# A change to a kernel

A Trainium2 kernel in raw Bass. Each change is traced through the code before it is run; then its result is given, and at the end why.

## The inputs

From the reference program:

~~~python
D_MODEL = 1024
BATCH = 1
SEQ = 128
DEPTH = 2
DEC_BATCH = 1
DEC_SEQ = 512
PAST_LEN = 256
GRID_W = 64
N_HEADS = 8
KV_HEADS = 2
HEAD_DIM = 64
Q_GROUP = N_HEADS // KV_HEADS
WINDOW = 128
BLOCK = 128
ROPE_THETA = 10000.0
R_HEADS = 8
R_HEAD = 64
RW = R_HEADS * R_HEAD
LORA_W = 64
LORA_A = 64
LORA_G = 128
ATT_Q = N_HEADS * HEAD_DIM
ATT_KV = KV_HEADS * HEAD_DIM
D_IN = ATT_Q + 2 * ATT_KV + 3 * RW
MIX_W = ATT_Q + RW
D_FF = 2816
N_EXPERTS = 8
TOP_K = 2
D_FF_EXPERT = 1408
N_DENSE = (DEPTH + 1) // 2
N_MOE = DEPTH // 2
NORM_EPS = 1e-6
GN_EPS = 64e-5
NEG_INF = -1e30
kernel_name = 'hybrid_dit_rwkv7_swa_prefix_step'
_drawn_inputs = setup_inputs
def setup_inputs(seed: int = 0) -> dict:
    key = jax.random.key(seed)
    ks = iter(jax.random.split(key, 48))
    def nrm(shape, scale):
        return jax.random.normal(next(ks), shape, jnp.float32) * scale
    D = D_MODEL
    return {
        'x_prompt': nrm((BATCH, SEQ, D), 1.0),
        'x_sample': nrm((DEC_BATCH, DEC_SEQ, D), 1.0),
        'cache_k': nrm((DEC_BATCH, DEPTH, PAST_LEN, KV_HEADS, HEAD_DIM), 1.0),
        'cache_v': nrm((DEC_BATCH, DEPTH, PAST_LEN, KV_HEADS, HEAD_DIM), 1.0),
        'state_rwkv': nrm((DEC_BATCH, DEPTH, 2, R_HEADS, R_HEAD, R_HEAD), 0.5),
        'c': nrm((DEC_BATCH, D), 1.0),
        'c_ctx': nrm((D,), 1.0),
        'w_mod': nrm((DEPTH, D, 6 * D), 0.5 * D ** -0.5),
        'b_mod': nrm((DEPTH, 6 * D), 0.02),
        'g_pre_mix': 1.0 + nrm((DEPTH, D), 0.1),
        'g_post_mix': 1.0 + nrm((DEPTH, D), 0.1),
        'g_pre_ffn': 1.0 + nrm((DEPTH, D), 0.1),
        'g_post_ffn': 1.0 + nrm((DEPTH, D), 0.1),
        'w_in': nrm((DEPTH, D, D_IN), D ** -0.5),
        'mu_shift': 0.5 + nrm((DEPTH, 3 * RW), 0.1),
        'w_o': nrm((DEPTH, MIX_W, D), MIX_W ** -0.5),
        'attn_sink': nrm((DEPTH, N_HEADS), 0.5),
        'rw_w0': -0.5 + nrm((DEPTH, 2, RW), 0.5),
        'rw_w1': nrm((DEPTH, 2, D, LORA_W), D ** -0.5),
        'rw_w2': nrm((DEPTH, 2, LORA_W, RW), 0.1 * LORA_W ** -0.5),
        'rw_a0': nrm((DEPTH, 2, RW), 0.5),
        'rw_a1': nrm((DEPTH, 2, D, LORA_A), D ** -0.5),
        'rw_a2': nrm((DEPTH, 2, LORA_A, RW), 0.5 * LORA_A ** -0.5),
        'rw_g1': nrm((DEPTH, D, LORA_G), D ** -0.5),
        'rw_g2': nrm((DEPTH, LORA_G, RW), LORA_G ** -0.5),
        'rw_k_k': 0.85 + nrm((DEPTH, RW), 0.05),
        'rw_k_a': 1.0 + nrm((DEPTH, RW), 0.05),
        'rw_r_k': nrm((DEPTH, R_HEADS, R_HEAD), 0.1),
        'rw_ln_g': 1.0 + nrm((DEPTH, RW), 0.1),
        'rw_ln_b': nrm((DEPTH, RW), 0.02),
        'ffn_w1': nrm((N_DENSE, D, D_FF), D ** -0.5),
        'ffn_w3': nrm((N_DENSE, D, D_FF), D ** -0.5),
        'ffn_w2': nrm((N_DENSE, D_FF, D), D_FF ** -0.5),
        'moe_router': nrm((N_MOE, D, N_EXPERTS), D ** -0.5),
        'moe_w1': nrm((N_MOE, N_EXPERTS, D, D_FF_EXPERT), D ** -0.5),
        'moe_w3': nrm((N_MOE, N_EXPERTS, D, D_FF_EXPERT), D ** -0.5),
        'moe_w2': nrm((N_MOE, N_EXPERTS, D_FF_EXPERT, D), D_FF_EXPERT ** -0.5),
    }
def setup_inputs(seed=0):
    import zlib
    import numpy as np
    out = dict(_drawn_inputs(seed))
    spreads = {}
    factors = {'attn_sink': 28.2, 'rw_w1': 2.679, 'rw_w2': 3.21, 'rw_ln_b': 3.372}
    for name, (base, spread) in spreads.items():
        noise = np.random.default_rng([zlib.crc32(name.encode()), seed]).standard_normal(out[name].shape)
        drawn = base * np.exp(spread * noise) if base else spread * noise
        out[name] = __import__('jax').numpy.asarray(drawn.astype(out[name].dtype))
    for name, factor in factors.items():
        out[name] = (out[name] * factor).astype(out[name].dtype)
    return out
~~~

## The kernel

This version passes the check below. Parts that the changes do not touch are left out, as marked.

~~~python
from contextlib import ExitStack
import numpy as np
import concourse.bass as bass
from concourse import mybir
ALU = mybir.AluOpType
ACT = mybir.ActivationFunctionType
AX = mybir.AxisListType
F32 = mybir.dt.float32
F32R = mybir.dt.float32r
I32 = mybir.dt.int32
BF16 = mybir.dt.bfloat16
P = 128
D = 1024
KC = D // P
# ... lines 15 to 17 left out
NT = T // P
DEPTH = 2
PAST = 256
NH, KVH, HD = 8, 2, 64
# ... lines 22 to 31 left out
NE = 8
DFE = 1408
FT = DFF // P
FE = DFE // P
CAP = 256
RANK_CAP = [256, 240, 208, 192, 176, 160, 144, 128]
RANK_AT = [0, 1, 2, 3, 4, 5, 6, 7]
CAPS = [RANK_CAP[r] for r in RANK_AT]
# ... lines 40 to 48 left out
WO_B = 8
DENSE_B = 3 * FT
EXP_B = 3 * FE
# ... lines 52 to 56 left out
WO_AT = [4 * MOD_MID + PROJ_B, PROJ_AT[1] + PROJ_B + 4 * (2 * MOD_G - MOD_MID)]
FFN_AT = [WO_AT[0] + WO_B, WO_AT[1] + WO_B]
N_BLOCKS = FFN_AT[1] + NE * EXP_B
MOE_FIRST = N_BLOCKS - NE * EXP_B
# ... lines 61 to 78 left out
def constants():
# ... lines 80 to 86 left out
    for ch in range(P):
# ... lines 88 to 103 left out
    ch = i % HD
# ... lines 105 to 138 left out
        self.name, self.sem, self.count, self.last = name, sem, {}, None
    def sig(self, what):
        self.count[what] = self.count.get(what, 0) + 1
        self.last = (self.sem[what], self.count[what])
        return self.sem[what], 1
# ... lines 144 to 149 left out
def build(nc, blocks, x_all, small, cond, sinkrows, router, low2, cache_k, cache_v, state, consts,
          y_all, new_k, new_v, new_state, h_rows, y_rows, h_plain):
    ctx = ExitStack()
    with ctx:
# ... lines 154 to 180 left out
        ps = ctx.enter_context(nc.psum_tensor("ps", [P, 8, 512], F32))
        sem = {n: ctx.enter_context(nc.semaphore(n)) for n in SEMS}
# ... lines 183 to 300 left out
        w_ffn = take_r("w_ffn", 3 * D, b=3, d=D)
# ... lines 302 to 322 left out
        key, rank, pos, cap_e, eid, over_e, y_base = (take(NE) for _ in range(7))
# ... lines 324 to 330 left out
        htok = take(NT * D, i=NT, d=D)
        cursor[0] = 0
        htok_lo = take_r("htok_lo", NT * D, i=NT, d=D)
# ... lines 334 to 337 left out
        hg0 = take_r("hg0", 2 * KC * CAP, h=2, c=KC, s=CAP)
# ... lines 339 to 341 left out
        ge_hi = take_r("ge_hi", 2 * CAP, f=2, s=CAP)
        ge_lo = take_r("ge_lo", 2 * CAP, f=2, s=CAP)
        SEL_AT = cursor[0]
        sel = take_r("sel", NT * CAP, i=NT, s=CAP)
        selT = take_r("selT", 2 * T, s=2, t=T)
        sel_f = take(NT * CAP, i=NT, s=CAP)
# ... lines 348 to 351 left out
        htok_hi = take_r("htok_hi", NT * D, i=NT, d=D)
        cursor[0] = MIX_END
        hg1 = take_r("hg1", 2 * KC * CAP, h=2, c=KC, s=CAP)
        cursor[0] = ATT_AT
        htok_lo0 = take_r("htok_lo0", NT * D, i=NT, d=D)
        cursor[0] = FFN_END
        sel0 = take_r("sel0", NT * CAP, i=NT, s=CAP)
# ... lines 359 to 368 left out
        def hg(k):
            return hg1 if k < NE and k % 2 else hg0
        def slots(k):
            return CAPS[k] if k < NE else CAP
        def tiles(k):
            return [(s, min(P, slots(k) - P * s)) for s in range((slots(k) + P - 1) // P)]
# ... lines 375 to 382 left out
            return 4 + (2 * f + w) % 3
        def up_at(f, w):
# ... lines 385 to 390 stand in the diff
            return ps[:, bank, 0:2 * n].rearrange("p (h n) -> p n h", h=2)
        u_sum, v_sum = ftmp[:, 0, CAP:2 * CAP], ftmp[:, 1, CAP:2 * CAP]
# ... lines 393 to 398 left out
        flag_i = sb("flag_i", [1, 16], I32)
# ... lines 400 to 413 left out
        def mm_split(nc, dst, w_hi, w_lo, m_hi, m_lo, start, stop):
            nc.tensor.matmul(dst, w_hi, m_hi, start=start, stop=False)
            nc.tensor.matmul(dst, w_hi, m_lo, start=False, stop=False)
            return nc.tensor.matmul(dst, w_lo, m_hi, start=False, stop=stop)
        def mm640_split(nc, n, w_hi, w_lo, h_hi, h_lo, start, stop):
            for h in range(2):
                sl = slice(320 * h, 320 * h + 320)
                mm = mm_split(nc, pair_r(n)[:, sl], w_hi, w_lo, h_hi[:, sl], h_lo[:, sl], start, stop)
# ... lines 422 to 425 left out
        def MOE_SP(sp):
            def body():
                sp.wait_ge(sem["post_tmp"], post_before(3) + NT)
                sp.dma_start(htok[:, :, :], h_plain.rearrange("(i p) d -> p i d", p=P)).then_inc(sem["h_back"], 16)
                for m in range(2 * NE * EXP_B):
                    n = N_BLOCKS + m
                    sp.wait_ge(sem["block_used"], n - RING + 1)
                    sp.dma_start(ring[:, n % RING, :], blocks[MOE_FIRST + m % (NE * EXP_B)]).then_inc(ring_sem[n % RING], 16)
            with_flag(sp, flag_of(sp), body)
        def flag_of(eng):
            eng.wait_ge(sem["rt_rank"], 3)
            return eng.value_load(flag_i[0:1, 0:1], min_val=0, max_val=T + CAP)
        def with_flag(eng, r, body):
            with eng.If(r > CAP):
# ... lines 440 to 535 left out
        def decay_slots(u):
            return slice(0, 2) if u % 2 == 0 else slice(1, 3)
# ... lines 538 to 561 left out
        X_FFN = [2 * KC, 5 * KC]
# ... lines 563 to 572 left out
        def ffn_high(n):
            m, last = n - FFN_AT[0], n - FFN_AT[0] - DENSE_B + 3
# ... lines 575 to 578 left out
            return w_ffn[:, n % 3, :]
        def ff_blocks(g):
            return FFN_AT[0] + 3 * FF_GROUPS[g][0]
# ... lines 582 to 587 left out
        def norm_cols(g):
            return (slice(CTX, T), slice(512, 1024)) if g else (slice(0, CTX), slice(384, 512))
# ... lines 590 to 593 left out
        def _(sp):
            sp.dma_start(con[:, :], consts).then_inc(sem["consts_in"], 16)
            sp.dma_start(par[:, :], small).then_inc(sem["cond_in"], 16)
            sp.dma_start(condT[:, :, :], cond).then_inc(sem["cond_in"], 16)
            sp.dma_start(sink[:, :], sinkrows).then_inc(sem["cond_in"], 16)
            sp.dma_start(rout[:, :, :], router).then_inc(sem["cond_in"], 16)
            expert = []
# ... lines 601 to 607 stand in the diff
                    sp.dma_start(ring[:, n % RING, :], blocks[n]).then_inc(ring_sem[n % RING], 16)
                else:
                    p, c = divmod(n - MOE_FIRST, EXP_B)
                    sp.dma_start(ring[:, n % RING, :], blocks[bass.ds(expert[p] * EXP_B + (MOE_FIRST + c), 1)].rearrange("n p d -> p (n d)")).then_inc(ring_sem[n % RING], 16)
                if n == 3:
                    sp.dma_start(x[:, :, :], x_all.rearrange("(i p) d -> p i d", p=P)).then_inc(sem["x_in"], 16)
            MOE_SP(sp)
        @block.tensor
        def _(pe):
# ... lines 617 to 639 left out
            def mod_block(q, bank):
                b = blk()
                for j in range(2):
                    kc = 2 * q + j
                    t = kc % 4
                    mm = nc.tensor.matmul(ps[32 * t:32 * t + 32, bank, :], cond32[:, kc, :], b[:, j * 512:(j + 1) * 512], start=kc < 4, stop=kc >= 4)
                mm.then_inc(sem["block_used"], 1)
                used[0] += 1
            def mod_turn(m, bank):
                pe.wait_ge(sem["mod_row"], m + 1)
                for j in range(4):
                    mm = nc.tensor.matmul(ps[:, bank, 2 * j:2 * j + 2], modrow[:, j * P:(j + 1) * P], C("turn"), start=True, stop=True)
# ... lines 652 to 674 left out
            def norm_into(k, first, w_h, hi):
                for kc in range(KC + 2):
# ... lines 677 to 679 left out
                    if j >= 0:
                        if j == 0:
                            w_l = first_split()
                        pe.wait_ge(sem["x_lo"], first + j + 1)
# ... lines 684 to 1101 left out
            def wo_first(l, i, fc):
                if i == 0:
                    pe.wait_ge(sem["x_lo"], X_FFN[l] - WO_B + fc + 1)
# ... lines 1105 to 1217 left out
            def ff_last(g, f0, f1):
                first, n = used[0], (f1 - f0) // 2
                held = [(ffn_high(first + d), ring_lo[:, (first + d) % RING, :]) for d in range(2 * n)]
                for i in range(NT):
                    tok = slice(i * P, (i + 1) * P)
                    def part(h, f):
                        w_h, w_l = held[n * h + (f - f0) // 2]
                        half = slice(f % 2 * 512, (f % 2 + 1) * 512)
# ... lines 1226 to 1245 left out
            def route_phase():
# ... lines 1247 to 1259 left out
                nc.tensor.matmul(ps[:, 1, 0:NT * NE], C("before"), msk.rearrange("p i e -> p (i e)"), start=True, stop=False, skip_group_check=True)
                for j in range(NT):
                    n = NT - j
                    mm = nc.tensor.matmul(ps[:, 1, (j + 1) * NE:(NT + 1) * NE].rearrange("p (n e) -> p n e", e=NE), C("ones"),
                                          msk[:, j, :].unsqueeze(1).broadcast_to([P, n, NE]), start=False, stop=j == NT - 1, skip_group_check=True)
                mm.then_inc(sem["rt_cum"], 1)
                tokens(4)
            def logits(first):
                pe.wait_ge(sem["rt_w"], 1)
                for kc in range(first, first + 4):
                    pe.wait_ge(sem["norm_ev_act"], KC * 3 + kc + 1)
                    pe.wait_ge(sem["norm_ev_dve"], KC * 3 + kc + 1)
                    r = slice(32 * (kc - first), 32 * (kc - first) + 32)
# ... lines 1273 to 1276 left out
            def tokens(i):
                if i >= 3:
                    pe.wait_ge(sem["htok_ev"], i - 2)
# ... lines 1280 to 1298 stand in the diff
                    pe.wait_ge(sem["selt_ev"], turns_before(n) + 1)
                for i in range(NT):
                    mm = nc.tensor.transpose(pair640(3 if n else 1)[:, i * P:(i + 1) * P], sel_f[:, i, s * P:(s + 1) * P], ident)
                mm.then_inc(sem["selt_tr"], 1)
            def up(k, f):
                m, n = hg(k), slots(k)
                for w in range(2):
                    if 2 * f + w >= 3:
                        pe.wait_ge(sem["up_ev"], up_before(k, f, w) - 2)
# ... lines 1308 to 1313 stand in the diff
                    done(mm)
            def down(k, g):
                pe.wait_ge(sem["eh_lo"], hidden_before(k) + g + 1)
                w_h, w_l = split_blk(w_ffn)
                for s, rows in tiles(k):
                    r = slice(s * P, s * P + rows)
                    for h in range(2):
                        half = slice(h * 512, (h + 1) * 512)
# ... lines 1322 to 1324 left out
            def combine(n):
                for i in range(NT):
# ... lines 1327 to 1329 left out
                    for h in range(2):
# ... lines 1331 to 1335 left out
                        for s in range(2 if n else LAST_TILES):
                            half = slice(h * 512, (h + 1) * 512)
                            w = selT[:, s, i * P:(i + 1) * P]
                            nc.tensor.matmul(ps[:, 6 + m % 2, :], w, ye_hi[:, s, half], start=s == 0, stop=False)
                            mm = nc.tensor.matmul(ps[:, 6 + m % 2, :], w, ye_lo[:, s, half], start=False, stop=s == (1 if n else LAST_TILES - 1))
# ... lines 1341 to 1348 stand in the diff
                    if f >= 1:
                        if f == 1 and e >= 1:
# ... lines 1351 to 1353 left out
                    if kc is not None:
                        if kc == 0:
                            pe.wait_ge(sem["hg_in"], 16 * (e + 1))
                        else:
                            pe.wait_ge(sem["gat_lo"], KC * (e + 1) + kc)
                        for s, _ in tiles(e + 1):
                            mm = nc.tensor.transpose(ps[:, 7, s * P:(s + 1) * P], gt[:, s, kc * P:(kc + 1) * P], ident)
                        mm.then_inc(sem["gat_mm"], 1)
                    if e == NE - 1 and 8 <= f < 8 + LAST_TILES:
                        pe.wait_ge(sem["sel_dve"], 2)
# ... lines 1364 to 1367 left out
            def moe_pass(k, n):
                gather(k, n)
# ... lines 1370 to 1373 left out
                pe.wait_ge(sem["gat_lo"], KC * (k + 1))
# ... lines 1375 to 1405 left out
        def _(act):
# ... lines 1407 to 1416 left out
            def w_hi(high, n):
                slots = high.shape[1]
                act.wait_ge(ring_sem[n % RING], 16 * (n // RING + 1))
                act.wait_ge(sem["block_used"], n - slots + 1)
                A(high[:, n % slots, :], ring[:, n % RING, :], ACT.Copy).then_inc(*E.sig("w_hi"))
            def mod_row(m, bank):
# ... lines 1423 to 1425 left out
                A(modrow[:, :], ps[:, bank, :], ACT.Copy).then_inc(*E.sig("mod_row"))
# ... lines 1427 to 1659 left out
            def wo_weight(l, fc):
                n = WO_AT[l] + fc
                act.wait_ge(ring_sem[n % RING], 16 * (n // RING + 1))
                A(w_wo[:, fc, :], ring[:, n % RING, :], ACT.Copy).then_inc(*E.sig("w_hi"))
# ... lines 1664 to 1705 left out
            def wo_phase(l):
# ... lines 1707 to 1730 left out
                if l == 0:
# ... lines 1732 to 1734 left out
                    w_first_hi(FFN_AT[0] + 1)
# ... lines 1736 to 1739 left out
            def w_first_hi(n):
                act.wait_ge(ring_sem[n % RING], 16 * (n // RING + 1))
                act.wait_ge(sem["block_used"], n - 1)
                A(ffn_high(n), ring[:, n % RING, :], ACT.Copy).then_inc(*E.sig("w_hi"))
# ... lines 1744 to 1753 left out
            def dense_phase(l):
                first = FFN_AT[l]
# ... lines 1756 to 1773 left out
                for i in range(NT):
                    for h in range(2):
                        half = slice(h * 512, (h + 1) * 512)
# ... lines 1777 to 1785 left out
            def ff_w_hi(n):
                act.wait_ge(ring_sem[n % RING], 16 * (n // RING + 1))
                act.wait_ge(sem["block_used"], min(n - 2, FFN_AT[0] + DENSE_B - 6))
                A(ffn_high(n), ring[:, n % RING, :], ACT.Copy).then_inc(*E.sig("w_hi"))
            def route_phase():
                act.wait_ge(sem["rt_lg"], 1)
                A(logit_rows, pair640(0), ACT.Copy).then_inc(*E.sig("rt_row"))
                for i in range(NT):
                    act.wait_ge(sem["htok_tr"], i + 1)
# ... lines 1795 to 1801 stand in the diff
                    A(gate[:, j, :], lg[:, j, :], ACT.Exp, bias=rstat[:, j:j + 1]).then_inc(*E.sig("rt_exp"))
# ... lines 1803 to 1811 stand in the diff
            def hidden(k, f, more):
                first, n = FFN_AT[1] + k * EXP_B, slots(k)
                w_hi(w_ffn, first + up_at(f, 0) + 3)
# ... lines 1815 to 1818 left out
                if more or f < FE - 1:
                    w_hi(w_ffn, first + up_at(f, 1) + 3)
                act.wait_ge(sem["eh_g"], hidden_before(k) + f + 1)
                A(ge_hi[:, f % 2, 0:n], v_sum[:, 0:n], ACT.Copy).then_inc(*E.sig("eh_hi"))
                if f >= 1 and (more or f < FE - 1):
                    w_hi(w_ffn, first + up_at(f, 1) + 4)
# ... lines 1825 to 1836 stand in the diff
                        fin_diags(4 * (f - 2), 4 * (f - 1))
                first = FFN_AT[1] + e * EXP_B
                act.wait_ge(sem["block_used"], first + EXP_B)
                if e < NE - 1:
# ... lines 1841 to 1845 left out
                    w_hi(w_ffn, first + EXP_B + 2)
# ... lines 1847 to 1849 left out
                for n in range(2 * n_tiles):
                    A(ye_hi[:, n // 2, (n % 2) * 512:(n % 2 + 1) * 512], ps[:, n, :], ACT.Copy).then_inc(*E.sig("ey_ev"))
# ... lines 1852 to 1858 stand in the diff
                    hidden(k, f, k not in LAST_PASS)
                act.wait_ge(sem["block_used"], first + EXP_B)
                out_hi(2)
                if k not in LAST_PASS:
                    w_hi(w_ffn, first + EXP_B + 2)
            for l in range(DEPTH):
# ... lines 1865 to 1878 left out
                else:
# ... lines 1880 to 1885 left out
                    def body():
                        next_phase()
                        act.wait_ge(sem["h_back"], 16)
                        for n in range(3):
                            w_hi(w_ffn, N_BLOCKS + n)
# ... lines 1891 to 1897 left out
        def _(dve):
# ... lines 1899 to 1910 left out
            def w_lo(high, n):
                split[0] += 1
                dve.wait_ge(sem["w_hi"], split[0])
                dve.wait_ge(ring_sem[n % RING], 16 * (n // RING + 1))
                V.tensor_tensor(ring_lo[:, n % RING, :], ring[:, n % RING, :], high[:, n % high.shape[1], :], ALU.subtract).then_inc(*E.sig("w_lo"))
            def x_lo(low, x_f, high):
                x_split[0] += 1
                dve.wait_ge(sem["x_hi"], x_split[0])
                V.tensor_tensor(low, x_f, high, ALU.subtract).then_inc(*E.sig("x_lo"))
            def mod_bias(m, bank):
# ... lines 1921 to 1938 left out
                    V.scalar_tensor_tensor(tiny[:, 16:32], tiny[:, 0:16], 1.0, cf, ALU.add, ALU.mult).then_inc(*E.sig("dve_step"))
# ... lines 1940 to 1988 left out
                        V.tensor_tensor(sh[:, 0:CTX], pr[:, 0:128], pr[:, 2:130], ALU.add).then_inc(*E.sig("dve_step"))
                        V.tensor_tensor(sh[:, CTX:T], pr[:, 129:641], pr[:, 131:643], ALU.add).then_inc(*E.sig("dve_step"))
# ... lines 1991 to 2005 left out
                V.tensor_tensor(stat(t, 4), stat(t, 2), stat(t, 3), ALU.add).then_inc(*E.sig("dve_step"))
# ... lines 2007 to 2021 left out
            def att_phase(l):
                sinks = sink[:, l * NH:(l + 1) * NH].rearrange("p (g c) -> p c g", g=2)
                for t in range(N_ATT + 4):
                    if 2 <= t < N_ATT + 2:
                        divide(l, t - 2)
                    if t < N_ATT:
                        dve.wait_ge(sem["at_s"], l * N_ATT + t + 1)
                        V.tensor_reduce(by_tile(stat(t, 4)) if t < N_CTXU else stat(t, 4), scores_of(t), AX.X, ALU.max).then_inc(*E.sig("dve_step"))
                        dve.wait_ge(*E.own_last())
                        V.tensor_tensor(by_tile(stat(t, 1)), by_tile(stat(t, 4)), sinks[:, query_tiles(t), :], ALU.max).then_inc(*E.sig("dve_step"))
                        dve.wait_ge(*E.own_last())
                        V.tensor_scalar(stat(t, 0), stat(t, 1), -1.0, None, ALU.mult).then_inc(*E.sig("dve_step"))
                        V.tensor_tensor(by_tile(stat(t, 1)), sinks[:, query_tiles(t), :], by_tile(stat(t, 1)), ALU.subtract).then_inc(*E.sig("at_max"))
# ... lines 2035 to 2050 left out
                V.tensor_scalar(t.bitcast(I32), v.bitcast(I32), 1, None, ALU.logical_shift_right).then_inc(*E.sig("dve_step"))
                dve.wait_ge(*E.own_last())
                V.tensor_scalar(r.bitcast(I32), t.bitcast(I32), -1.0, float(0x5F3759DF), ALU.mult, ALU.add).then_inc(*E.sig("dve_step"))
                for k in range(4):
                    dve.wait_ge(*E.own_last())
                    V.scalar_tensor_tensor(t, r, -0.5, r, ALU.mult, ALU.mult).then_inc(*E.sig("dve_step"))
                    dve.wait_ge(*E.own_last())
                    V.tensor_tensor(t, t, v, ALU.mult).then_inc(*E.sig("dve_step"))
# ... lines 2059 to 2079 left out
                V.tensor_tensor(by_head(at_dst[:, t, :, :]), src[:, :, :, w, :], spread5(C(up), len(tiles)), ALU.mult).then_inc(*E.sig("dve_step"))
# ... lines 2081 to 2176 left out
                    V.scalar_tensor_tensor(b_dec[:, :], kdt[:, :], 1.0, kk, ALU.add, ALU.mult).then_inc(*E.sig("dve_step"))
# ... lines 2178 to 2202 left out
            def wo_weight(l, fc):
                n = WO_AT[l] + fc
                split[0] += 1
                dve.wait_ge(sem["w_hi"], split[0])
                dve.wait_ge(ring_sem[n % RING], 16 * (n // RING + 1))
                V.tensor_tensor(ring_lo[:, n % RING, :], ring[:, n % RING, :], w_wo[:, fc, :], ALU.subtract).then_inc(*E.sig("w_lo"))
            def gn_center(l, c, src):
                y = oT[:, 4 + c, :]
                dve.wait_ge(sem["gn_mean_mm"], l * NPAIR + c + 1)
                V.tensor_tensor(y, y, pair640(src), ALU.subtract).then_inc(*E.sig("gn_cent"))
# ... lines 2213 to 2268 left out
                V.tensor_scalar(pstat[:, i:i + 1], pstat[:, i:i + 1], 1.0 / D, NORM_EPS, ALU.mult, ALU.add).then_inc(*E.sig("dve_step"))
# ... lines 2270 to 2281 left out
                V.tensor_scalar(nstat[:, i:i + 1], nstat[:, i:i + 1], 1.0 / D, NORM_EPS, ALU.mult, ALU.add).then_inc(*E.sig("dve_step"))
# ... lines 2283 to 2288 left out
            def wo_phase(l):
# ... lines 2290 to 2297 left out
                if l == 0:
                    for n in (FFN_AT[0], FFN_AT[0] + 1):
                        split[0] += 1
                        dve.wait_ge(sem["w_hi"], split[0])
                        dve.wait_ge(ring_sem[n % RING], 16 * (n // RING + 1))
                        V.tensor_tensor(ring_lo[:, n % RING, :], ring[:, n % RING, :], ffn_high(n), ALU.subtract).then_inc(*E.sig("w_lo"))
# ... lines 2304 to 2307 left out
            def dense_phase(l):
                first = FFN_AT[l]
                ff_w_lo(first + 2)
                for g, (f0, f1) in enumerate(FF_GROUPS):
                    last = g == len(FF_GROUPS) - 1
                    for f in range(f0, f1):
                        n = ff_blocks(g) + 2 * (f - f0)
                        dve.wait_ge(sem["eh_th"], f + 1)
                        V.scalar_tensor_tensor(ftmp[:, f % 2, :], ftmp[:, f % 2, :], 1.0, pair_r(ff_pair(g, f, 0)), ALU.add, ALU.mult).then_inc(*E.sig("dve_step"))
# ... lines 2317 to 2320 left out
                        V.tensor_tensor(g_lo[:, f - f0, :], g_f[:, f - f0, :], g_hi[:, f - f0, :], ALU.subtract).then_inc(*E.sig("eh_lo"))
# ... lines 2322 to 2336 left out
                for i in range(NT):
                    vec = ff_vec[:, min(i, 1), :]
                    for h in range(2):
                        half = slice(h * 512, (h + 1) * 512)
# ... lines 2341 to 2350 left out
            def ff_w_lo(n):
                split[0] += 1
                dve.wait_ge(sem["w_hi"], split[0])
                dve.wait_ge(ring_sem[n % RING], 16 * (n // RING + 1))
                V.tensor_tensor(ring_lo[:, n % RING, :], ring[:, n % RING, :], ffn_high(n), ALU.subtract).then_inc(*E.sig("w_lo"))
            def sum_half(g, h, used):
                dve.wait_ge(sem["block_used"], used)
                half = slice(h * 512, (h + 1) * 512)
# ... lines 2359 to 2364 left out
            def route_phase():
                dve.wait_ge(sem["rt_mm"], 1)
                V.tensor_copy(lg, ps[:, 0, 0:40].rearrange("p (i e) -> p i e", i=NT)).then_inc(*E.sig("dve_step"))
# ... lines 2368 to 2371 left out
                V.tensor_scalar(rstat[:, 0:5], m8[:, :, 0], -1.0, None, ALU.mult).then_inc(*E.sig("dve_step"))
                V.tensor_tensor(msk, lg, m8[:, :, 1:2].broadcast_to([P, NT, NE]), ALU.is_ge).then_inc(*E.sig("rt_max"))
                for i in range(2):
                    x_lo(htok_lo0[:, i, :], htok[:, i, :], htok_hi[:, i, :])
                dve.wait_ge(sem["rt_cum"], 1)
                V.scalar_tensor_tensor(rk, ps[:, 1, 0:40].rearrange("p (i e) -> p i e", i=NT), 1.0, msk, ALU.add, ALU.mult).then_inc(*E.sig("dve_step"))
                V.scalar_tensor_tensor(key, ps[:, 1, 40:48], float(NE), C("iota")[:, 0:NE], ALU.mult, ALU.subtract).then_inc(*E.sig("dve_step"))
                dve.wait_ge(*E.own_last())
                V.tensor_tensor(above, key.unsqueeze(1).broadcast_to([P, NE, NE]), key.unsqueeze(2).broadcast_to([P, NE, NE]), ALU.is_gt).then_inc(*E.sig("dve_step"))
                V.tensor_scalar(rk, rk, -1.0, None, ALU.add).then_inc(*E.sig("rt_rank"))
                dve.wait_ge(*E.own_last_of("dve_step"))
                V.tensor_reduce(rank, above, AX.X, ALU.add).then_inc(*E.sig("dve_step"))
# ... lines 2384 to 2391 left out
                V.tensor_reduce(eid, ptmp[:, 0].rearrange("p e q -> p q e"), AX.X, ALU.add).then_inc(*E.sig("dve_step"))
                V.tensor_reduce(rstat[:, 20:25], mtmp, AX.X, ALU.add).then_inc(*E.sig("dve_step"))
# ... lines 2394 to 2402 stand in the diff
                V.tensor_reduce(y_base, ptmp[:, 1], AX.X, ALU.add).then_inc(*E.sig("dve_step"))
                V.tensor_reduce(rstat[:, 16:17], over_e, AX.X, ALU.max).then_inc(*E.sig("dve_step"))
# ... lines 2405 to 2412 stand in the diff
                V.scalar_tensor_tensor(dst, ranks, 1.0, place[:, :, p].unsqueeze(1).broadcast_to([P, NT, NE]), ALU.add, ALU.mult).then_inc(*E.sig("dve_step"))
            def gates():
                dve.wait_ge(sem["rt_exp"], NT)
                V.tensor_tensor(gate, gate, msk, ALU.mult).then_inc(*E.sig("dve_step"))
                dve.wait_ge(*E.own_last())
                V.tensor_reduce(rstat[:, 5:10], gate, AX.X, ALU.add).then_inc(*E.sig("dve_step"))
# ... lines 2419 to 2426 left out
                V.scalar_tensor_tensor(posn, pos.unsqueeze(1).broadcast_to(wide), float(ROWS), rk, ALU.mult, ALU.add).then_inc(*E.sig("dve_step"))
                dve.wait_ge(*E.own_last())
                V.scalar_tensor_tensor(posn, posn, 1.0, msk, ALU.add, ALU.mult).then_inc(*E.sig("dve_step"))
                dve.wait_ge(*E.own_last())
                V.tensor_reduce(pick[:, 1, :], posn, AX.X, ALU.max).then_inc(*E.sig("dve_step"))
                V.tensor_scalar(posm, posn, -1.0, float(2 * NE * ROWS), ALU.mult, ALU.add).then_inc(*E.sig("dve_step"))
                dve.wait_ge(*E.own_last())
                V.tensor_tensor(posm, posm, msk, ALU.mult).then_inc(*E.sig("dve_step"))
                dve.wait_ge(*E.own_last())
                V.tensor_reduce(pick[:, 0, :], posm, AX.X, ALU.max).then_inc(*E.sig("dve_step"))
                dve.wait_ge(*E.own_last())
                V.tensor_scalar(pick[:, 0, :], pick[:, 0, :], -1.0, float(2 * NE * ROWS), ALU.mult, ALU.add).then_inc(*E.sig("dve_step"))
                dve.wait_ge(*E.own_last())
                V.tensor_scalar(send_i, pick, -1.0, None, ALU.add).then_inc(*E.sig("ix_ev"))
            def weights():
# ... lines 2442 to 2444 left out
                V.tensor_tensor(posm, gate, place[:, :, NE - 1].unsqueeze(1).broadcast_to(wide), ALU.mult).then_inc(*E.sig("dve_step"))
                V.tensor_tensor(main, rk, cap_e.unsqueeze(1).broadcast_to(wide), ALU.is_lt).then_inc(*E.sig("dve_step"))
                dve.wait_ge(*E.own_last())
                V.tensor_reduce(last_rk, mtmp, AX.X, ALU.add).then_inc(*E.sig("dve_step"))
                V.tensor_reduce(last_gate, posm, AX.X, ALU.add).then_inc(*E.sig("dve_step"))
                V.tensor_tensor(main, main, msk, ALU.mult).then_inc(*E.sig("dve_step"))
                V.tensor_tensor(yrow, rk, y_base.unsqueeze(1).broadcast_to(wide), ALU.add).then_inc(*E.sig("dve_step"))
                dve.wait_ge(*E.own_last())
                V.scalar_tensor_tensor(main, pos.unsqueeze(1).broadcast_to(wide), float(NE - 1), main, ALU.is_lt, ALU.mult).then_inc(*E.sig("dve_step"))
                dve.wait_ge(*E.own_last())
                for w in range(2):
                    V.tensor_tensor(posm, posn, pick[:, w, :].unsqueeze(2).broadcast_to(wide), ALU.is_equal).then_inc(*E.sig("dve_step"))
                    dve.wait_ge(*E.own_last())
                    V.tensor_tensor(posm, posm, main, ALU.mult).then_inc(*E.sig("dve_step"))
                    dve.wait_ge(*E.own_last())
                    V.tensor_tensor(mtmp, posm, gate, ALU.mult).then_inc(*E.sig("dve_step"))
                    V.tensor_tensor(posm, posm, yrow, ALU.mult).then_inc(*E.sig("dve_step"))
                    dve.wait_ge(*E.own_last())
                    V.tensor_reduce(wgt[:, w, :], mtmp, AX.X, ALU.add).then_inc(*E.sig("dve_step"))
# ... lines 2464 to 2467 left out
            def moe_start(low):
                for i in range(NT):
                    x_lo(low[:, i, :], htok[:, i, :], htok_hi[:, i, :])
            def select(k, n, e, base):
                dve.wait_ge(sem["gat_mm"], KC * k)
# ... lines 2473 to 2475 left out
                for i in range(NT):
                    V.tensor_scalar(sel[:, i, :], C("iota"), rstat[:, 20 + i:21 + i], None, ALU.is_equal).then_inc(*E.sig("dve_step"))
                for i in range(NT):
                    ins = V.tensor_scalar(sel_f[:, i, :], C("iota"), rstat[:, 20 + i:21 + i], None, ALU.is_equal)
                    ins.then_inc(*E.sig("sel_dve" if i == NT - 1 else "dve_step"))
            def select_last():
                dve.wait_ge(sem["gat_mm"], NE * KC)
# ... lines 2483 to 2492 stand in the diff
                dve.wait_ge(sem["block_used"], first + up_at(f, 0) + 1)
                V.tensor_reduce(u, summed(up_bank(f, 0), n), AX.X, ALU.add).then_inc(*E.sig("up_ev"))
                w_lo(w_ffn, first + up_at(f, 0) + 3)
# ... lines 2496 to 2503 left out
                if more or f < FE - 1:
                    w_lo(w_ffn, first + up_at(f, 1) + 3)
                dve.wait_ge(sem["eh_hi"], hidden_before(k) + f + 1)
                dve.wait_ge(sem["eh_g"], hidden_before(k) + f + 1)
                V.tensor_tensor(ge_lo[:, f % 2, 0:n], v, ge_hi[:, f % 2, 0:n], ALU.subtract).then_inc(*E.sig("eh_lo"))
                if f >= 1 and (more or f < FE - 1):
                    w_lo(w_ffn, first + up_at(f, 1) + 4)
            def out_lo(n):
                for m in range(4 if n else 2 * LAST_TILES):
                    dve.wait_ge(sem["ey_ev"], out_before(n) + m + 1)
                    half = slice((m % 2) * 512, (m % 2 + 1) * 512)
                    V.tensor_tensor(ye_lo[:, m // 2, half], ps[:, m, :], ye_hi[:, m // 2, half], ALU.subtract).then_inc(*E.sig("ey_lo"))
# ... lines 2516 to 2528 left out
                V.scalar_tensor_tensor(fo[:, i, :], yback[:, i % 2, 1, :], wgt[:, 1, i:i + 1], fo[:, i, :], ALU.mult, ALU.add).then_inc(*E.sig("back_ev"))
            def moe_expert(e):
# ... lines 2531 to 2537 stand in the diff
                for f in range(FE):
# ... lines 2539 to 2545 stand in the diff
                        select_last()
                    if e == NE - 1 and 4 <= f < 4 + NT:
                        take_back(f - 4)
                if e < NE - 1:
                    w_lo(w_ffn, first + EXP_B + 2)
# ... lines 2551 to 2553 left out
            def moe_pass(k, n):
# ... lines 2555 to 2561 stand in the diff
                        select(k + 1, n + 1, (k + 1) % NE, CAP * ((k + 1) // NE - 1))
                out_lo(n)
                combine(n, e)
                if k not in LAST_PASS:
                    w_lo(w_ffn, first + EXP_B + 2)
            for l in range(DEPTH):
# ... lines 2568 to 2577 left out
                else:
# ... lines 2579 to 2583 left out
                    def body():
                        next_phase()
                        for n in range(3):
                            w_lo(w_ffn, N_BLOCKS + n)
                        V.tensor_tensor(rk, rk, cap_e.unsqueeze(1).broadcast_to([P, NT, NE]), ALU.subtract).then_inc(*E.sig("dve_step"))
                        dve.wait_ge(*E.own_last())
                        select(NE, 1, 0, 0)
                        moe_start(htok_lo)
# ... lines 2592 to 2599 left out
        def _(pool):
# ... lines 2601 to 2622 left out
            def moe_rows():
                pool.wait_ge(sem["ix_ev"], 1)
                for i in range(NT):
                    pool.wait_ge(sem["htok_ev"], i + 1)
# ... lines 2627 to 2629 left out
                pool.dma_start(h_plain.rearrange("(i p) d -> p i d", p=P), htok[:, :, :]).then_inc(sem["h_out"], 16)
                pool.wait_ge(sem["sent"], 16 * 2 * NT)
                def fetch(e):
                    pool.wait_ge(sem["gat_mm"], KC * e)
# ... lines 2634 to 2729 left out
def kernel(**a):
# ... lines 2731 to 2793 left out
    for name, v in ins.items():
        v = np.ascontiguousarray(v)
        arrays["in_" + name] = v
        args.append(nc.dram_tensor("in_" + name, v.shape, mybir.dt.from_np(v.dtype), kind="ExternalInput").ap())
    for name, shape in (("y_all", (T, D)), ("new_k", (DEPTH, CTX, KVH * HD)), ("new_v", (DEPTH, CTX, KVH * HD)),
                        ("new_state", (DEPTH, 2, NPAIR, P, HD))):
        args.append(nc.dram_tensor("out_" + name, shape, F32, kind="ExternalOutput").ap())
    for name, rows in (("h_rows", NE * ROWS), ("y_rows", Y_AT[NE - 1]), ("h_plain", T)):
        args.append(nc.dram_tensor(name, (rows, D), F32, kind="Internal").ap())
# ... lines 2803 to 2808 left out
~~~

## The check

Each version is built for the chip and then run in the instruction-level simulator with its race detector on. The run must end, and the outputs must be finite and agree with the reference within bounds. A version can fail by a data race, a semaphore race, a deadlock, NaN or inf, wrong values, a read of memory that it has not written, or a refusal by the build. The simulator fills memory that was never written with NaN and refuses most reads of bytes that still belong to an earlier tile. The race detector takes semaphore waits and drains, with what follows from them, as order. Queue order serves between TensorE's matmuls and transposes, except in the row-tile case below; on another engine it does not order a compute instruction's write after an earlier compute instruction's read, whatever the distance. It also counts as data races, when nothing orders them, two engines on one PSUM bank and 32-partition quadrant, reads included; two matmuls from different row tiles of one tiling mode into one bank and quadrant; and two Pool instructions in which different Q7 cores both read or both write the same 16 partitions, the cores being counted from each operand's start partition. A wait on an engine's compute instruction covers its earlier compute instructions. Most reads of SBUF or PSUM bytes last written under another tensor's name are refused, padding included.

## Change 1, to the kernel above

~~~diff
--- before.py
+++ after.py
@@ -385,6 +385,14 @@
             return 2 * f + w + max(0, f - 1)
         def up_before(k, f, w):
             return 2 * FE * k + 2 * f + w
+        def gathered(k, kc):
+            n = slots(k)
+            if k == 0:
+                return ps[:, kc % 4, (kc // 4) * CAP:(kc // 4) * CAP + n]
+            return ps[:, 7 if k < NE else 4 + kc % 2, 0:n]
+        FIRST_ORDER = (0, 4, 1, 5, 2, 6, 3, 7)
+        def gathered_no(k, kc):
+            return KC * k + (FIRST_ORDER.index(kc) if k == 0 else kc) + 1
         def halves(bank, n):
             return ps[:, bank, 0:2 * n].rearrange("p (h n) -> p h n", h=2)
         def summed(bank, n):
@@ -601,7 +609,9 @@
             for n in range(N_BLOCKS):
                 if n == MOE_FIRST:
                     sp.wait_ge(sem["rt_rank"], 2)
-                    expert = [sp.value_load(flag_i[0:1, 1 + p:2 + p], min_val=0, max_val=NE - 1) for p in range(NE)]
+                if n >= MOE_FIRST and (n - MOE_FIRST) % EXP_B == 0:
+                    p = (n - MOE_FIRST) // EXP_B
+                    expert.append(sp.value_load(flag_i[0:1, 1 + p:2 + p], min_val=0, max_val=NE - 1))
                 if n >= RING:
                     sp.wait_ge(sem["block_used"], n - RING + 1)
                 if n < MOE_FIRST:
@@ -1280,19 +1290,28 @@
                 for kc in range(KC):
                     mm = nc.tensor.transpose(pair(1 + i % 3)[:, kc * P:(kc + 1) * P], hT_route[:, kc, i * P:(i + 1) * P], ident)
                 mm.then_inc(sem["htok_tr"], 1)
+            def gather_first():
+                pe.wait_ge(sem["sel_dve"], 1)
+                pe.wait_ge(sem["htok_ev"], 4)
+                for i in range(NT):
+                    pe.wait_ge(sem["x_lo"], X_FFN[1] + i + 1)
+                    for kc in FIRST_ORDER:
+                        ch, dst = slice(kc * P, (kc + 1) * P), gathered(0, kc)
+                        nc.tensor.matmul(dst, htok_hi[:, i, ch], sel0[:, i, 0:CAPS[0]], start=i == 0 and kc < 4, stop=False, skip_group_check=True)
+                        mm = nc.tensor.matmul(dst, htok_lo0[:, i, ch], sel0[:, i, 0:CAPS[0]], start=False, stop=i == NT - 1, skip_group_check=True)
+                        if i == NT - 1:
+                            mm.then_inc(sem["gat_mm"], 1)
             def gather(k, n):
-                pe.wait_ge(sem["sel_dve"], n + 2 if n else 1)
-                if n <= 1:
-                    pe.wait_ge(sem["x_lo"], X_FFN[1] + (n + 1) * NT)
-                lo, pick_rows = (htok_lo0, sel0) if n == 0 else (htok_lo, sel)
+                pe.wait_ge(sem["sel_dve"], n + 2)
+                if n == 1:
+                    pe.wait_ge(sem["x_lo"], X_FFN[1] + 2 * NT)
                 for kc in range(KC):
-                    b = 4 + kc % 2
                     if kc >= 2:
                         pe.wait_ge(sem["gat_lo"], KC * k + kc - 1)
                     for i in range(NT):
                         ch = slice(kc * P, (kc + 1) * P)
-                        nc.tensor.matmul(ps[:, b, 0:CAP], htok_hi[:, i, ch], pick_rows[:, i, :], start=i == 0, stop=False)
-                        mm = nc.tensor.matmul(ps[:, b, 0:CAP], lo[:, i, ch], pick_rows[:, i, :], start=False, stop=i == NT - 1)
+                        nc.tensor.matmul(gathered(k, kc), htok_hi[:, i, ch], sel[:, i, :], start=i == 0, stop=False)
+                        mm = nc.tensor.matmul(gathered(k, kc), htok_lo[:, i, ch], sel[:, i, :], start=False, stop=i == NT - 1)
                     mm.then_inc(sem["gat_mm"], 1)
             def turn_sel(n, s):
                 if s == 1:
@@ -1308,6 +1327,8 @@
                     w_h, w_l = split_blk(w_ffn)
                     both = halves(up_bank(f, w), n)
                     for kc in range(KC):
+                        if k == 0 and f == 0 and w == 0:
+                            pe.wait_ge(sem["gat_lo"], kc + 1)
                         c = slice(kc * P, (kc + 1) * P)
                         nc.tensor.matmul(both, w_h[:, c], m[:, :, kc, 0:n], start=kc == 0, stop=False)
                         mm = nc.tensor.matmul(both[:, 0, :], w_l[:, c], m[:, 0, kc, 0:n], start=False, stop=kc == KC - 1)
@@ -1341,8 +1362,9 @@
                         mm.then_inc(sem["comb_mm"], 1)
             def moe_expert(e):
                 if e == 0:
-                    gather(0, 0)
-                pe.wait_ge(sem["gat_lo"], KC * (e + 1))
+                    gather_first()
+                else:
+                    pe.wait_ge(sem["gat_lo"], KC * (e + 1))
                 for f in range(FE + 1):
                     if f < FE:
                         up(e, f)
@@ -1795,7 +1817,7 @@
                     A(htok[:, i, :], pair(1 + i % 3), ACT.Copy).then_inc(*E.sig("htok_ev"))
                     act.wait_ge(sem["htok_ev"], i + 1)
                     A(htok_hi[:, i, :], htok[:, i, :], ACT.Copy).then_inc(*E.sig("x_hi"))
-                for n in range(3):
+                for n in range(2):
                     w_hi(w_ffn, FFN_AT[1] + n)
                 act.wait_ge(sem["rt_max"], 1)
                 for j in range(NT):
@@ -1803,9 +1825,9 @@
             def moe_start():
                 for i in range(NT):
                     A(htok_hi[:, i, :], htok[:, i, :], ACT.Copy).then_inc(*E.sig("x_hi"))
-            def gather_ev(k, kc, bank):
-                act.wait_ge(sem["gat_mm"], KC * k + kc + 1)
-                A(hg(k)[:, 0, kc, 0:slots(k)], ps[:, bank, 0:slots(k)], ACT.Copy).then_inc(*E.sig("gat_ev"))
+            def gather_ev(k, kc):
+                act.wait_ge(sem["gat_mm"], gathered_no(k, kc))
+                A(hg(k)[:, 0, kc, 0:slots(k)], gathered(k, kc), ACT.Copy).then_inc(*E.sig("gat_ev"))
             def turn_ev(n, s):
                 act.wait_ge(sem["selt_tr"], turns_before(n) + s + 1)
                 A(selT[:, s, :], pair640(3 if n else 1), ACT.Copy).then_inc(*E.sig("selt_ev"))
@@ -1825,12 +1847,14 @@
             def moe_expert(e):
                 if e == 0:
                     for kc in range(KC):
-                        gather_ev(0, kc, 4 + kc % 2)
+                        gather_ev(0, kc)
+                        if kc == 3:
+                            w_hi(w_ffn, FFN_AT[1] + 2)
                 for f in range(FE):
                     hidden(e, f, e < NE - 1)
                     kc = early(e, f)
                     if kc is not None:
-                        gather_ev(e + 1, kc, 7)
+                        gather_ev(e + 1, kc)
                     if e == NE - 1 and 8 <= f < 8 + LAST_TILES:
                         turn_ev(0, f - 8)
                     if e == NE - 1 and 2 <= f < 6:
@@ -1852,7 +1876,7 @@
             def moe_pass(k, n):
                 first = FFN_AT[1] + k * EXP_B
                 for kc in range(KC):
-                    gather_ev(k, kc, 4 + kc % 2)
+                    gather_ev(k, kc)
                 for s in range(2):
                     turn_ev(n, s)
                 for f in range(FE):
@@ -2394,9 +2418,11 @@
                 V.tensor_reduce(cap_e, ptmp[:, 1], AX.X, ALU.add).then_inc(*E.sig("dve_step"))
                 dve.wait_ge(*E.own_last())
                 V.tensor_copy(flag_i[0:1, 1:1 + NE], eid[0:1, :]).then_inc(*E.sig("rt_rank"))
+                V.tensor_tensor(over_e, ps[:, 1, 40:48], cap_e, ALU.subtract).then_inc(*E.sig("dve_step"))
                 for i in range(NT):
                     V.tensor_scalar(sel0[:, i, :], C("iota"), 1.0, rstat[:, 20 + i:21 + i], ALU.add, ALU.is_equal).then_inc(*E.sig("sel_dve" if i == NT - 1 else "dve_step"))
-                V.tensor_tensor(over_e, ps[:, 1, 40:48], cap_e, ALU.subtract).then_inc(*E.sig("dve_step"))
+                for i in range(2, NT):
+                    x_lo(htok_lo0[:, i, :], htok[:, i, :], htok_hi[:, i, :])
                 V.tensor_tensor(ptmp[:, 0], place, C("iota")[:, 0:NE].unsqueeze(1).broadcast_to([P, NE, NE]), ALU.mult).then_inc(*E.sig("dve_step"))
                 V.tensor_tensor(ptmp[:, 1], place, C("y_at").unsqueeze(1).broadcast_to([P, NE, NE]), ALU.mult).then_inc(*E.sig("dve_step"))
                 dve.wait_ge(*E.own_last())
@@ -2405,8 +2431,6 @@
                 V.tensor_reduce(pos, ptmp[:, 0], AX.X, ALU.add).then_inc(*E.sig("dve_step"))
                 dve.wait_ge(*E.own_last())
                 V.tensor_scalar(flag_i[0:1, 0:1], rstat[0:1, 16:17], float(CAP), None, ALU.add).then_inc(*E.sig("rt_rank"))
-                for i in range(2, NT):
-                    x_lo(htok_lo0[:, i, :], htok[:, i, :], htok_hi[:, i, :])
                 places()
                 w_lo(w_ffn, FFN_AT[1])
             def at_place(dst, ranks, p):
@@ -2483,10 +2507,10 @@
                 for i in range(NT):
                     ins = V.tensor_scalar(sel_f[:, i, 0:LAST_TILES * P], C("iota")[:, 0:LAST_TILES * P], 1.0, last_rk[:, i:i + 1], ALU.add, ALU.is_equal)
                     ins.then_inc(*E.sig("sel_dve" if i == NT - 1 else "dve_step"))
-            def gather_lo(k, kc, bank):
+            def gather_lo(k, kc):
                 dve.wait_ge(sem["gat_ev"], KC * k + kc + 1)
                 m, n = hg(k), slots(k)
-                V.tensor_tensor(m[:, 1, kc, 0:n], ps[:, bank, 0:n], m[:, 0, kc, 0:n], ALU.subtract).then_inc(*E.sig("gat_lo"))
+                V.tensor_tensor(m[:, 1, kc, 0:n], gathered(k, kc), m[:, 0, kc, 0:n], ALU.subtract).then_inc(*E.sig("gat_lo"))
             def hidden(k, f, more):
                 first, n = FFN_AT[1] + k * EXP_B, slots(k)
                 t, u, v = ftmp[:, f % 2, 0:n], u_sum[:, 0:n], v_sum[:, 0:n]
@@ -2531,7 +2555,7 @@
                 first = FFN_AT[1] + e * EXP_B
                 if e == 0:
                     for kc in range(KC):
-                        gather_lo(0, kc, 4 + kc % 2)
+                        gather_lo(0, kc)
                         if kc in (3, 7):
                             w_lo(w_ffn, first + 1 + kc // 4)
                     gates()
@@ -2539,7 +2563,7 @@
                     hidden(e, f, e < NE - 1)
                     kc = early(e, f)
                     if kc is not None:
-                        gather_lo(e + 1, kc, 7)
+                        gather_lo(e + 1, kc)
                     if e == 1 and f == 1:
                         weights()
                     if e == NE - 1 and f == 2:
@@ -2555,7 +2579,7 @@
                 e = k % NE
                 first = FFN_AT[1] + k * EXP_B
                 for kc in range(KC):
-                    gather_lo(k, kc, 4 + kc % 2)
+                    gather_lo(k, kc)
                 for f in range(FE):
                     hidden(k, f, k not in LAST_PASS)
                     if f == FE // 2 and k not in LAST_PASS:
~~~

### Trace

1. The hunks, in order.
- Helpers: `gathered` puts k=0 chunks in banks 0 to 3, two 256-column halves per bank. `gathered_no` numbers gat_mm counts by FIRST_ORDER.
- SP: each `value_load` of flag_i moves to the head of its expert's blocks.
- PE: new `gather_first` (sel0, htok_hi, htok_lo0, banks 0-3, gat_mm). `gather` loses its n=0 case.
- PE `up`: waits gat_lo chunk by chunk for k=0, f=0, w=0. `moe_expert(0)` drops the single wait on gat_lo 8.
- ACT: the third w_hi moves after chunk 3. `gather_ev` uses `gathered_no` and `gathered`.
- DVE: over_e goes before sel0 and x_lo 2..4 goes earlier. `gather_lo` uses `gathered`.
- `moe_pass` callers drop the bank argument.

2. SP loads. For n = MOE_FIRST, `sp.wait_ge(sem["rt_rank"], 2)` comes first, then p=0 is loaded and appended. At n = MOE_FIRST+EXP_B, p=1 is appended, so `expert[p]` exists before each use. The second rt_rank increment is on the copy into `flag_i[0:1, 1:1 + NE]`. The third writes only element 0, which these loads do not touch. Nothing is lost here.

3. Do the paired halves in one bank clear each other's accumulation? With i=0 the order is 0,4,1,5,2,6,3,7. kc=0 has start True and clears bank 0's bits. Its two matmuls then set columns 0..255. kc=4 has start False on columns 256..511, whose bits are clear, so the first matmul overwrites and the second adds. For i=1..4 every start is False and everything accumulates. The Trainium skill's PSUM page allows this idiom: `first_mm` only on the first matmul in the bank, with disjoint columns. CAPS[0]=256, so two halves make 512 fp32 columns, exactly one bank. Values are sound.

4. Who used banks 0 to 3 before? Bank 1 holds the cumulative counts. DVE reads them for rk, key and over_e, all now issued before the last sel0 increment, and `pe.wait_ge(sem["sel_dve"], 1)` covers earlier DVE work. Bank 0 gave lg to DVE, likewise earlier. ACT's read of `pair640(0)` precedes its htok_ev copies, so `pe.wait_ge(sem["htok_ev"], 4)` covers it and the token copies for i=0..3. The definition of `pair` is left out. The fifth copy precedes its x_hi, whose x_lo is awaited only before i=4. Whether `pair(2)`, used for i=4, lies outside banks 0-3 cannot be read off the printed lines.

5. x_lo counts. DVE issues i=0,1 in the route phase and then 2,3,4, still in order. `gather_first` waits for X_FFN[1]+1 through +5. Each x_lo waits on x_hi, which ACT emits after htok copies that depend on PE `tokens`, issued before `gather_first`. There is no cycle. htok_lo0[:, i] is written before its read.

6. Weight splits. ACT converts blocks 0 and 1, then block 2 after chunk 3, requiring block_used >= FFN_AT[1]+2-3+1 = FFN_AT[1], already reached before the experts. DVE calls w_lo for block 0 in routing, block 1 after gather_lo 3, and block 2 after gather_lo 7. The w_hi order is the same, so `split` counts match. PE's `up(0,0)` with w=0 needs only block 0, and chunk kc waits for gat_lo kc+1. DVE emits gat_lo in kc order 0..7, so the waits name the right chunks. No deadlock appears.

7. Now the evacuation of the shared banks. On the last trip, i=4, PE issues in this order:
- kc=0: two matmuls to bank 0, columns 0..255; gat_mm becomes 1.
- kc=4: two matmuls to bank 0, columns 256..511; gat_mm becomes 2.
- kc=1 (bank 1) gives 3, kc=5 (bank 1) gives 4, and so on to 8.

ACT's first call is `gather_ev(0, 0)`: `gathered_no(0,0)` is KC*0 + index(0) + 1 = 1. So `act.wait_ge(sem["gat_mm"], 1)` releases it once kc=0 ends, and `A(hg(k)[:, 0, kc, 0:slots(k)], gathered(k, kc), ACT.Copy)` reads bank 0, columns 0..255, on 128 partitions.

Is kc=4's last pair of matmuls ordered against that read? PE's `for kc in FIRST_ORDER` has no wait between kc=0 and kc=4 at i=4; its only wait is the x_lo one at the head of the trip. ACT's wait does not cover the second increment. So a TensorE write and a ScalarE read of bank 0, in every quadrant, are unordered. Disjoint columns do not help: the Trainium skill's PSUM page says a collision is by bank and quadrant, not by address. Middle trip: kc=1 waits for 3 while kc=5 into bank 1 is count 4, the same hole. kc=3 waits for 7 while kc=7 into bank 3 is count 8, the same again.

8. Could an earlier ACT wait already imply count 2? Only this gather brings gat_mm above 0, and the visible ACT waits before the call are rt_max and the block_used, ring and htok ones, all met without it. Some ACT lines between are left out; the printed first wait in this chain still asks for 1 only.

9. ACT against DVE in one bank. `gather_lo(0, 0)` waits for gat_ev 1 and reads bank 0. ACT later issues `gather_ev(0, 4)`, which reads bank 0 after gat_mm 2. Nothing printed makes ACT wait for gat_lo 1; the w_hi between waits on ring and block_used only. `gather_ev(0,4)` and `gather_lo(0,0)` are therefore unordered reads of one bank. The same holds for 5 with 1, 6 with 2 and 7 with 3. Formerly PE's gat_lo wait before refilling the bank gave this order; `gather_first` has no such wait.

10. Remaining places. `up(0,0)` writes bank 4, outside 0-3. For k>=1, `gathered` returns bank 7, and for k>=8 bank 4+kc%2 with 256 columns, the same places as the removed arguments; `gathered_no` there is KC*k+kc+1 as before. `gather` keeps its gat_lo wait from kc=2. In the n=1 pass, x_lo X_FFN[1]+10 equals the former (n+1)*NT.

11. Weighing. Arithmetic, counts and liveness hold, so wrong values and a hang are unlikely. The first fault met is PE writing chunk 4 into bank 0 while ACT may read chunk 0 from it, unordered on every schedule. The ACT and DVE reads of one bank follow. The forecast is a data race by PSUM bank conflict.

Verdict before the run: it fails with a data race (chance of passing: 4 in 100).

### Result

The version failed with a data race.

~~~text
PsumBankConflict: PSUM bank conflict (core 0): Activation READ(ps) and the earlier PE WRITE(ps) both use PSUM bank 0, partitions 0-31, and nothing orders them: the earlier instruction is PE instruction #15585 and engine Activation is only synchronized with PE instructions through #15583.
Prior Instruction I-21125 :  PE Matmult out=[dt.float32@ps_set+256:[[4096, 128], [1, 256]]] in=[dt.float32r@sel0_74_set+1024:[[1280, 128], [1, 256]], dt.float32r@htok_lo0_73_set+4608:[[5120, 128], [1, 128]]] start_tensor_calc=False stop_tensor_calc=True tile_size=(128, 128) tile_position=(0, 0)  update:S[gat_mm]++1
Current Instruction I-39814 : ACT Activation wait:S[gat_mm]>=1 out=[dt.float32r@hg0_64_set:[[4096, 128], [1, 256]]] in=[dt.float32@ps_set:[[4096, 128], [1, 256]], 0, 1, 0] func=ActivationFunctionType.Copy  update:S[gat_ev]++1
~~~

## Trying a fix

Step 7: ACT I-39814 waits for gat_mm 1, PE #15583, while #15585, chunk 4's last matmul at ps+256, writes bank 0. Step 9 adds ACT against DVE reads. Both need order: wait for the pair's second count, and gat_lo before ACT's second half.

~~~diff
--- before.py
+++ after.py
@@ -393,5 +393,5 @@
         FIRST_ORDER = (0, 4, 1, 5, 2, 6, 3, 7)
         def gathered_no(k, kc):
-            return KC * k + (FIRST_ORDER.index(kc) if k == 0 else kc) + 1
+            return KC * k + (2 * (kc % 4) + 1 if k == 0 else kc) + 1
         def halves(bank, n):
             return ps[:, bank, 0:2 * n].rearrange("p (h n) -> p h n", h=2)
@@ -1828,4 +1828,6 @@
             def gather_ev(k, kc):
                 act.wait_ge(sem["gat_mm"], gathered_no(k, kc))
+                if k == 0 and kc >= 4:
+                    act.wait_ge(sem["gat_lo"], kc - 3)
                 A(hg(k)[:, 0, kc, 0:slots(k)], gathered(k, kc), ACT.Copy).then_inc(*E.sig("gat_ev"))
             def turn_ev(n, s):
~~~

Chunks 0 to 3 now wait for gat_mm 2, 4, 6 and 8, so PE has finished the bank. Chunks 4 to 7 wait for gat_lo 1 to 4, so DVE has left it. No cycle arises: gat_lo 1 to 4 need only gat_ev 1 to 4, and DVE's split of block 1 needs a w_hi issued earlier. The moved x_lo and left-out overlays of memory remain the risk. Chance of passing: 85 in 100.

The patched version passed the check.

The run confirms that the patched version passes; it was not run on a chip. The patch cures the fault. Both waits stand where two engines share a bank, so they add no order beyond need. What goes is the overlap of ACT's read of a bank's first half with PE's last writes to its second half, and of ACT's read of the second half with DVE's read of the first; the paired layout and the chunked waits of `up` stay. The gat_lo wait was not tested alone.

## Why change 1 failed

The deciding rule, on the Trainium skill's PSUM page, is that conflicts go by bank and quadrant, so disjoint columns do not help. By that page a real overlap on trn2 raises PSUM_COLLISION and mostly gives the reader wrong data, so a chip is exposed too. The earlier kernel kept one chunk at a time in bank 4 or 5, with PE's gat_lo wait before each refill.

The trace in hindsight. Step 7 decided it and holds. Step 9's second fault, ACT and DVE reading one bank, is not named by the message; the patched version orders those reads with its gat_lo wait, and no run shows that fault by itself. Step 4 left open where `pair(2)` lies, and step 8 rested partly on ACT lines left out; the message settles step 8. Step 8's list of visible waits leaves out `act.wait_ge(sem["rt_lg"], 1)`, which comes before the htok_ev copies that `gather_first` awaits, so its conclusion stands. Step 10 names only bank 4 for `up(0,0)`; with w=1 it also writes bank 5, likewise outside 0-3.

To carry over. When two independently evacuated PSUM regions are packed into one bank, check that each read is ordered, before or after, against every TensorE write to the same bank and quadrant, not only those to its own columns, and that reads by two engines there are ordered too.
